# A change to a kernel

A Trainium2 kernel in raw Bass. Each change is traced through the code before it is run; then its result is given, and at the end why.

## The inputs

From the reference program:

~~~python
D_MODEL = 1024
BATCH = 1
SEQ = 512
DEPTH = 1
D_CONV = D_MODEL
CONV_A_WIDTH = 31
D_RNN = 1536
N_RNN_HEADS = 16
RNN_HEAD_DIM = D_RNN // N_RNN_HEADS
CONV_B_WIDTH = 4
LRU_C = 8.0
D_FF = 4 * D_MODEL
EPS = 1e-6
SPLITS = (D_CONV, D_CONV, D_RNN, D_RNN, D_MODEL, D_MODEL)
D_IN = sum(SPLITS)
DEPTH_2 = 2
N_A_LAYERS = DEPTH_2 // 2
N_B_LAYERS = DEPTH_2 - N_A_LAYERS
HGRN_EXPAND = 128
HGRN_HEADS = D_MODEL // HGRN_EXPAND
HGRN_DK = HGRN_EXPAND
HGRN_DV = D_MODEL // HGRN_HEADS
HGRN_CHUNK = 64
MLA_HEADS = 16
MLA_NOPE = 128
MLA_ROPE = 64
MLA_V = 128
MLA_Q_LORA = 256
MLA_KV_LORA = 256
ROPE_THETA = 10000.0
QBLOCK = 128
D_FF_2 = 4 * D_MODEL
_drawn_inputs = setup_inputs
def setup_inputs(seed=0):
    out = dict(first_inputs(seed))
    for name, value in second_inputs(seed + 1).items():
        if name != "x":
            out[name + "_2"] = value
    return out
def setup_inputs(seed=0):
    import zlib
    import numpy as np
    out = dict(_drawn_inputs(seed))
    spreads = {}
    factors = {'g_mix': 4.281,
     'conv_a_b': 2.858,
     'ln_g': 5.279,
     'ln_b': 6.024,
     'b_rg_a': 8.0,
     'b_rg_x': 8.0,
     'g_mlp': 2.754,
     'hgrn_norm_2': 3.411,
     'hgrn_g_norm_2': 4.615,
     'mla_norm_2': 8.0,
     'mla_q_norm_2': 8.0,
     'kv_in_norm_2': 8.0,
     'kv_norm_2': 8.0,
     'final_norm_2': 8.806,
     'mlp_norm_2': 3.877}
    for name, (base, spread) in spreads.items():
        noise = np.random.default_rng([zlib.crc32(name.encode()), seed]).standard_normal(out[name].shape)
        drawn = base * np.exp(spread * noise) if base else spread * noise
        out[name] = __import__('jax').numpy.asarray(drawn.astype(out[name].dtype))
    for name, factor in factors.items():
        out[name] = (out[name] * factor).astype(out[name].dtype)
    return out
~~~

## The kernel

This version passes the check below. Parts that the changes do not touch are left out, as marked.

~~~python
from contextlib import ExitStack
import numpy as np
import concourse.bass as bass
from concourse import mybir
P = 128
T = 512
TB = T // P
D = 1024
KD = D // P
D_RNN = 1536
RT = D_RNN // P
TAPS_A = 31
TAPS_B = 4
HEADS_H = 8
HEADS_M = 16
# ... lines 16 to 46 left out
FIRST = {}
_at = 0
for _name, _n in CHUNKS:
    FIRST[_name] = _at
    _at += _n
N_CHUNKS = _at
MASK_COLUMNS = len(LEVELS) * 64 + P
BAND = [(0, 0), (1, 0), (0, 1), (1, 1), (2, 1), (1, 2), (2, 2)]
def build_program(nc, a, out):
    ctx = ExitStack()
    with ctx:
        top = [nc.sbuf_base + (-nc.sbuf_base) % 32]
        def place(name, shape, dt, at=None):
# ... lines 60 to 73 left out
        tmp, a_tmp = place("tmp", [P, 4, T], F32)
        rst, a_rst = place("rst", [P, 2, T], F32)
        X, _ = place("X", [P, KD, T], F32)
        XH, a_xh = place("XH", [P, KD, T], F32R)
        XL, _ = place("XL", [P, KD, T], F32R)
        S = top[0]
        TILE = T * 4
        x_tm, _ = place("x_tm", [P, TB, D], F32, S)
        CO, _ = place("CO", [P, KD, T], F32, S)
        LR, _ = place("LR", [P, 6, T], F32, S)
        MH, _ = place("MH", [P, KD, T], F32R, S)
        V, _ = place("V", [P, RT, T], F32, S + 8 * TILE)
        VGH, _ = place("VGH", [P, RT, T], F32R, S + 8 * TILE)
        G, _ = place("G", [P, RT, T], F32, S + 20 * TILE)
        VGL, _ = place("VGL", [P, RT, T], F32R, S + 20 * TILE)
        XBR_MORE = RT * 4 * 4
        XBR, _ = place("XBR", [P, RT, 4 + T], F32, S + 20 * TILE)
        SBG, _ = place("SBG", [P, KD, T], F32, S + 32 * TILE + XBR_MORE)
        ML, _ = place("ML", [P, KD, T], F32R, S + 32 * TILE + XBR_MORE)
        GA, _ = place("GA", [P, KD, T], F32, S + 40 * TILE + XBR_MORE)
        M, _ = place("M", [P, KD, T], F32, S + 40 * TILE + XBR_MORE)
        PAD = TAPS_A - 1
        UP, _ = place("UP", [P, 2, PAD + T], F32, a_tmp + 2 * TILE)
        VH, _ = place("VH", [P, 3, T], F32R, a_tmp)
        VL, _ = place("VL", [P, 3, T], F32R, a_tmp + 3 * TILE)
        assert a_rst == a_tmp + 4 * TILE
        at_end = S + 48 * TILE + XBR_MORE
        FH, _ = place("FH", [P, KD, T], F32R, S)
        FL, _ = place("FL", [P, KD, T], F32R, S + KD * TILE)
        base = S
        OH, _ = place("OH", [P, KD, T], F32R, base)
        OL, _ = place("OL", [P, KD, T], F32R, base + 8 * TILE)
# ... lines 106 to 119 left out
        HR, HZ, HQ, HK, HF, HGATE, HVF, HV, HE, HP, HQD, HKD, HEB, HSG, reset, HKT, HS, masks = made
        AH, _ = place("AH", [P, HEADS_M, T], F32R, a_xh)
        AL, _ = place("AL", [P, HEADS_M, T], F32R, S)
        base = S + 16 * TILE
        KN, _ = place("KN", [P, 4, T], F32, base)
        QN, _ = place("QN", [P, 4, T], F32, base + 4 * TILE)
        VT, _ = place("VT", [P, TB, 512], F32, base + 8 * TILE)
        TRIANGLE = TB * (TB + 1) // 2 * P
        PM, _ = place("PM", [P, 2, TRIANGLE], F32, base + 12 * TILE)
        PT, _ = place("PT", [P, TRIANGLE], F32, base + 17 * TILE)
        QR, _ = place("QR", [P, 4, T], F32, base + 20 * TILE)
        KR, _ = place("KR", [P, T], F32, base + 24 * TILE)
# ... lines 132 to 135 left out
        CKH, _ = place("CKH", [P, 2, T], F32R, base + 28 * TILE)
        CKL, _ = place("CKL", [P, 2, T], F32R, base + 30 * TILE)
        CQH, _ = place("CQH", [P, 2, T], F32R, a_tmp)
        CQL, _ = place("CQL", [P, 2, T], F32R, a_tmp + 2 * TILE)
        CQ, _ = place("CQ", [P, 8, T], F32, S + 8 * TILE)
        CK, _ = place("CK", [P, 8, T], F32, S)
        XH2, _ = place("XH2", [P, KD, T], F32R, base)
        XL2, _ = place("XL2", [P, KD, T], F32R, base + 8 * TILE)
# ... lines 144 to 146 left out
        ps = ctx.enter_context(nc.psum_tensor("ps", [P, 8, T], F32))
# ... lines 148 to 150 left out
        halves = sem("halves")
# ... lines 152 to 159 left out
        def s_(name):
            if name not in S_:
                S_[name] = sem(name)
            return S_[name]
# ... lines 164 to 171 left out
        def att(name, value):
            return s_(taken_over[name][0]), value + taken_over[name][1]
# ... lines 174 to 193 left out
        def sig(n, what):
            return s_(kind_of[n] + "_" + what)
        def at(n, what, value):
            stages = kinds[kind_of[n]]
            return sig(n, what), value + sum(signals(m, what) for m in stages[:stages.index(n)])
        def half_at(c, j=1):
            return 2 * c + (5 + j)
        def col(name, k=0, n=1):
            return vec[:, COLUMN[name] + k:COLUMN[name] + k + n]
# ... lines 203 to 214 left out
        class Count:
# ... lines 216 to 221 left out
            def wait(self, value=None):
                self.eng.wait_ge(self.sem, self.at if value is None else value)
        def inverse_act(act, n, width, dst=None):
            act.activation(rst[:, 0], ps[:, 7], ACT.Ln, bias=col("eps"), scale=1.0 / width).then_inc(sig(n, "ln"), 1)
            act.wait_ge(*at(n, "ln", 1))
            act.activation(rst[:, 1] if dst is None else dst, rst[:, 0], ACT.Exp, scale=-0.5)\
                .then_inc(sig(n, "inv"), 1)
        def norm_act(act, n, ready, split=True, first=None):
            for k in range(KD):
                act.wait_ge(*ready(k))
                if k >= 4:
                    act.wait_ge(*at(n, "mean", k - 3))
                act.activation(tmp[:, k % 4], X[:, k], ACT.Square).then_inc(sig(n, "sq"), 1)
            if first is not None:
# ... lines 236 to 238 left out
            if split:
                for k in range(KD):
                    act.wait_ge(*at(n, "t", k + 1))
                    act.activation(XH[:, k], tmp[:, 2 + k % 2], ACT.Copy).then_inc(sig(n, "hi"), 1)
        def norm_pe(pe, n):
            for k in range(KD):
                pe.wait_ge(*at(n, "sq", k + 1))
                pe.matmul(ps[:, 7], ones[:], tmp[:, k % 4], start=k == 0, stop=k == KD - 1)\
                    .then_inc(sig(n, "mean"), 1)
        def norm_dve(dve, n, gain, off=0, split=True, invert=True):
            if invert:
                dve.wait_ge(*at(n, "inv", 1))
            for k in range(KD + 1):
                if k < KD:
                    if split and k >= 2:
                        dve.wait_ge(*at(n, "lo", k - 1))
                    dve.scalar_tensor_tensor(tmp[:, 2 + k % 2] if split else X[:, k], X[:, k],
                                             col(gain, off + k), rst[:, 1], ALU.mult, ALU.mult)\
                        .then_inc(sig(n, "t"), 1)
                if split and k >= 1:
# ... lines 259 to 294 stand in the diff
        block = ctx.enter_context(nc.Block())
        @block.sync
        def _(sp):
            sp.dma_start(ident[:], a["ident"]).then_inc(ident_in, 16)
            for h in range(2):
                cols = slice(h * 512, h * 512 + 512)
                sp.dma_start(x_tm[:, :, cols], a["x"][:, :, cols].rearrange("b (t p) d -> p (b t) d", p=P)).then_inc(x_in[h], 16)
            sp.dma_start(vec[:], a["vectors"]).then_inc(consts_in, 16)
# ... lines 303 to 305 left out
            def load8(c, s, w, col0, row0=0, waited=False):
# ... lines 307 to 309 left out
                for h in range(2):
                    sp.dma_start(v[:, 4 * h:4 * h + 4],
                                 w[bass.ds(row0 + 512 * h, 512), bass.ds(col0, 256)]
                                 .rearrange("(k p) n -> p k n", p=P)).then_inc(raw_in[s], 16)
            def load1(c, s, w, col0, kt):
                slot_free(c)
                v = raw[:, s, 0:kt * P].rearrange("p (k n) -> p k n", k=kt)
                for h in range(2):
                    sp.dma_start(v[:, h * kt // 2:(h + 1) * kt // 2],
                                 w[h * kt * P // 2:(h + 1) * kt * P // 2, bass.ds(col0, P)]
# ... lines 320 to 335 left out
            with sp.Fori(0, 4) as i:
# ... lines 337 to 357 left out
                sp.sem_inc(raw_in[0], 32)
                slot_free(2 * i + c + 1)
                sp.sem_inc(s_("slot_seen"), 1)
# ... lines 361 to 448 left out
        def _(act):
            def split_hi(c, s):
                act.wait_ge(raw_in[s], 16 * (c - s) + 32)
                act.wait_ge(halves, 2 * c + 2)
                act.activation(w_hi[:, s], raw[:, s], ACT.Copy).then_inc(hi_done, 1)
# ... lines 454 to 474 left out
            with act.Fori(0, 4) as i:
                for j in range(4):
                    act.wait_ge(halves, half_at(2 * i + c + j // 2, j % 2))
# ... lines 478 to 485 left out
            def gelu_act(g):
                for j in range(3):
# ... lines 488 to 490 left out
                    act.activation(ps[:, 4 + j], G[:, 3 * g + j], ACT.Square).then_inc(s_("gb_zz"), 1)
# ... lines 492 to 500 left out
            act.activation(rst[:, 1], ps[:, 7], ACT.Copy, scale=1.0 / D).then_inc(s_("mu_done"), 1)
            for k in range(KD):
# ... lines 503 to 505 left out
                act.activation(tmp[:, k % 4], CO[:, k], ACT.Square).then_inc(s_("xc_sq"), 1)
            c = FIRST["sa"]
            act.wait_ge(s_("u_done"), KD)
            for i in range(2):
                for j in range(4):
                    act.wait_ge(halves, half_at(2 * i + c + j // 2, j % 2))
# ... lines 512 to 518 left out
                if i == 0:
# ... lines 520 to 523 left out
                    act.activation(rst[:, 1], rst[:, 0], ACT.Exp, scale=-0.5).then_inc(s_("ln_inv"), 1)
                    for k in range(KD):
# ... lines 526 to 528 left out
                        act.activation(tmp[:, k % 4], CO[:, k], ACT.Sigmoid, bias=col("ln_b", k)).then_inc(s_("ln_sg"), 1)
            act.wait_ge(halves, half_at(c + 3))
            for k in range(KD):
                act.wait_ge(s_("ln_u"), k + 1)
                act.activation(XH[:, k], CO[:, k], ACT.Copy).then_inc(s_("uh_done"), 1)
# ... lines 534 to 536 left out
            with act.Fori(0, 4) as i:
                act.wait_ge(halves, half_at(2 * i + c))
# ... lines 539 to 545 left out
                split_hi(2 * i + c + 2, 0)
                for j in range(3):
                    act.wait_ge(s_("lru_r"), 3 * i + j + 1)
                    act.wait_ge(s_("lru_iv"), 3 * i + j + 1)
                    act.activation(LR[:, 3 + j], LR[:, j], ACT.Tanh, scale=small[:, bass.ds(3 * i + 60 + j, 1)])\
                        .then_inc(s_("lru_t"), 1)
                for j in range(3):
                    act.wait_ge(s_("lru_t"), 3 * i + j + 1)
                    act.activation(LR[:, j], LR[:, j], ACT.Exp, scale=small[:, bass.ds(3 * i + 24 + j, 1)])\
                        .then_inc(s_("lru_e"), 1)
                for j in range(3):
                    act.activation(LR[:, 3 + j], LR[:, 3 + j], ACT.Sqrt, scale=-1.0).then_inc(s_("lru_s"), 1)
                split_hi(2 * i + c + 3, 1)
            c = FIRST["bo"]
            with act.Fori(0, 2) as i:
                for j in range(4):
                    act.wait_ge(s_("m_done"), 4 * i + j + 5)
# ... lines 563 to 577 stand in the diff
                            act.activation(FH[:, bass.ds(4 * i + j, 1)], tmp[:, j % 2:j % 2 + 1], ACT.Square)\
# ... lines 579 to 603 stand in the diff
                act.wait_ge(s_("f_sums"), n + 1)
                act.activation(rst[:, n], ps[:, 7] if n == 0 else rst[:, 1], ACT.Ln, bias=col("eps"), scale=1.0 / D)\
                    .then_inc(s_("f_ln"), 1)
                act.wait_ge(s_("f_ln"), n + 1)
                act.activation(rst[:, n], rst[:, n], ACT.Exp, scale=-0.5).then_inc(s_("f_r"), 1)
            c = FIRST["hg"]
            def gates_act(h, before=True):
                act.wait_ge(s_("h_q0"), h + 1)
                act.activation(HSG[:, 0], HZ[:], ACT.Sigmoid).then_inc(s_("hq_sg"), 1)
                act.wait_ge(s_("h_f0"), h + 1)
                act.activation(HF[:], HF[:], ACT.Sigmoid).then_inc(s_("hf_sg"), 1)
                split_hi(2 * h + c + 2, 0)
# ... lines 616 to 618 left out
            def decays_act(h, n):
# ... lines 620 to 628 left out
                split_hi(2 * h + c + 3, 1)
            def values_act(h, n):
                act.wait_ge(s_("h_vt"), h + 1)
                act.activation(HV[:, n].rearrange("p b v -> p (b v)"), ps[:, 3], ACT.Copy).then_inc(s_("h_v"), 1)
            def head_act(h, n, more=True):
# ... lines 634 to 637 left out
                act.activation(HKT[:].rearrange("p b d -> p (b d)"), ps[:, 7, 0:384], ACT.Copy).then_inc(s_("h_kt_c"), 1)
# ... lines 639 to 641 left out
                act.activation(tmp[:, 0], ps[:, 6], ACT.Square).then_inc(s_("h_sq"), 1)
# ... lines 643 to 645 left out
                act.activation(rst[:, 0], ps[:, 7], ACT.Ln, bias=col("eps"), scale=1.0 / P).then_inc(s_("h_ms"), 1)
                act.wait_ge(s_("h_ms"), h + 2)
                act.activation(rst[:, 1], rst[:, 0], ACT.Exp, scale=-0.5).then_inc(s_("h_inv"), 1)
                act.wait_ge(s_("h_t2"), h + 1)
                act.activation(OH[:, bass.ds(h, 1)], tmp[:, 1:2], ACT.Copy).then_inc(s_("oh_done"), 1)
            act.sem_inc(s_("h_ms"), 1)
            gates_act(0)
            decays_act(0, 0)
            values_act(0, 0)
            with act.Fori(0, HEADS_H // 2 - 1) as i:
                for n in range(2):
# ... lines 657 to 678 stand in the diff
                    act.activation(W[:, 4 + k], W[:, k], ACT.Square).then_inc(sig(n, "sq"), 1)
            def small_rest(n, W, hi):
                act.wait_ge(*at(n, "mean", 1))
                inverse_act(act, n, LORA, W[:, 6])
                for k in range(2):
                    act.wait_ge(*at(n, "t", k + 1))
                    act.activation(hi[:, k], W[:, 2 + k], ACT.Copy).then_inc(sig(n, "hi"), 1)
            small_squares("cq", CQ)
            split_hi(c + 4, 0)
            small_rest("cq", CQ, CQH)
            small_squares("ckv", CK)
            split_hi(c + 5, 1)
            small_rest("ckv", CK, CKH)
            c = FIRST["att"]
            act.sem_inc(att("a_exp", 0)[0], 4)
            act.sem_inc(att("a_ptc", 0)[0], 2)
            with act.Fori(0, 4) as i:
                for h in range(4):
                    act.wait_ge(halves, half_at(2 * i + c, 0))
                    act.activation(QN[:, h], ps[:, h], ACT.Copy).then_inc(att("qn_done", 0)[0], 1)
                for h in range(2):
                    act.wait_ge(halves, half_at(2 * i + c, 1))
                    act.activation(QR[:, 2 + h], ps[:, 4 + h], ACT.Copy).then_inc(att("qr_raw", 0)[0], 1)
                split_hi(2 * i + c + 2, 0)
                for h in range(4):
                    act.wait_ge(halves, half_at(2 * i + c + 1, 0))
                    act.activation(KN[:, h], ps[:, h], ACT.Copy).then_inc(att("kn_done", 0)[0], 1)
                for b in range(TB):
                    act.wait_ge(halves, half_at(2 * i + c + 1, 1))
                    act.activation(VT[:, b], ps[:, 4 + b], ACT.Copy).then_inc(att("vt_done", 0)[0], 1)
                split_hi(2 * i + c + 3, 1)
                def exps(h):
                    for b in range(TB):
                        act.wait_ge(*att("a_nmax", 16 * i + 4 * h + b + 1))
                        act.wait_ge(*att("a_pt", 16 * i + 4 * h + b + 1))
                        act.activation(PM[:, h % 2, rows(b)], ps[:, b, 0:(b + 1) * P], ACT.Exp,
                                       bias=small[:, 100 + b:101 + b], scale=SCALE,
                                       accum_out=small[:, 104 + b:105 + b]).then_inc(att("a_exp", 0)[0], 1)
                def turned(h):
                    for b in range(TB):
                        act.wait_ge(*att("a_pt", 16 * i + 4 * h + b + 9))
                        act.wait_ge(*att("a_pv", 4 * i + h + 1))
                        act.activation(PT[:, rows(b)], ps[:, 4 + b % 2, 0:(b + 1) * P], ACT.Copy).then_inc(att("a_ptc", 0)[0], 1)
                def out_hi(h):
                    act.wait_ge(*att("a_pv", 4 * i + h + 2))
                    act.activation(AH[:, bass.ds(4 * i + h, 1)], ps[:, 6:7], ACT.Copy).then_inc(att("ah_done", 0)[0], 1)
                exps(0)
                for h in range(4):
                    if h < 3:
# ... lines 728 to 744 stand in the diff
            act.wait_ge(s_("y_inv"), 1)
            act.activation(small[:, 100:104], small[:, 96:100], ACT.Exp, scale=-0.5).then_inc(s_("y_inv"), 1)
            act.wait_ge(s_("y_inv"), 2)
            for n in range(0, 2 * TB, 2):
                act.wait_ge(s_("y_turned"), n + 1)
                act.activation(y_half(n), ps[:, Y_BANKS[n]], ACT.Copy, scale=small[:, 100 + n % TB:101 + n % TB])\
                    .then_inc(s_("y_act"), 1)
        @block.vector
        def _(dve):
# ... lines 754 to 759 left out
            lam.put(dve.tensor_scalar(nl, col("lam", 0, 12), -1.0, None, ALU.mult))
            lam.wait()
            lam.put(dve.tensor_tensor(ab, nl, col("lam", 0, 12), ALU.max))
# ... lines 763 to 765 left out
            lc.put(dve.tensor_scalar(sm, e, 2.0, None, ALU.add))
# ... lines 767 to 774 left out
            for n in range(15, 1, -2):
                lc.wait()
                lc.put(dve.scalar_tensor_tensor(rr, rr, 1.0 / n, sm, ALU.add, ALU.mult))
            lc.wait()
            lc.put(dve.scalar_tensor_tensor(rr, rr, 1.0, zz, ALU.add, ALU.mult))
            lc.put(dve.tensor_scalar(nl, nl, 0.0, -4.0, ALU.max, ALU.mult))
            lc.wait()
            dve.scalar_tensor_tensor(ch, rr, -8.0, nl, ALU.mult, ALU.add).then_inc(s_("ch_done"), 1)
            dve.wait_ge(s_("ch_done"), 1)
            dve.tensor_scalar(e, ch, 2.0, None, ALU.mult).then_inc(s_("ch_done"), 1)
            dve.wait_ge(*at("n_mix", "lo", KD))
# ... lines 786 to 789 left out
            def conv_a(i):
# ... lines 791 to 795 left out
                for tap in range(TAPS_A):
                    for n in range(2):
# ... lines 798 to 801 left out
                        if tap == 0:
                            dve.wait_ge(s_("u_done"), 2 * i + n + 1)
                            dve.tensor_scalar(acc, src, w, dcol("conv_a_b", 2 * i + n), ALU.mult, ALU.add).then_inc(cs, 1)
                        elif tap == 1:
                            dve.tensor_scalar(acc, src, w, None, ALU.mult).then_inc(cs, 1)
                        else:
                            dve.wait_ge(cs, base + 2 * (tap - 2) + n + 1)
                            dve.scalar_tensor_tensor(dst, src, w, acc, ALU.mult, ALU.add).then_inc(cs, 1)
                for n in range(2):
                    t = bass.ds(2 * i + n, 1)
                    dve.wait_ge(cs, base + 2 * (TAPS_A - 1) + n + 1)
                    dve.tensor_tensor(CO[:, t], ps[:, 4 + n:5 + n], tmp[:, n:n + 1], ALU.add).then_inc(cs, 1)
# ... lines 814 to 816 left out
            for i in range(3):
                for k in range(TAPS_B):
                    for j in range(4):
# ... lines 820 to 825 left out
                        if k == 0:
# ... lines 827 to 829 left out
                            dve.tensor_scalar(acc, src, w, col("conv_b_b", t), ALU.mult, ALU.add).then_inc(part, 1)
# ... lines 831 to 852 left out
            for k in range(KD):
                dve.tensor_tensor(CO[:, k], CO[:, k], rst[:, 1], ALU.subtract).then_inc(s_("xc_done"), 1)
# ... lines 855 to 871 left out
            def gate_input(i):
                for j in range(3):
                    dve.tensor_scalar(VH[:, j:j + 1], V[:, bass.ds(3 * i + j, 1)], 1.0, None, ALU.mult).then_inc(s_("vh_done"), 1)
                for j in range(3):
                    dve.wait_ge(s_("vh_done"), 3 * i + j + 1)
                    dve.tensor_tensor(VL[:, j:j + 1], V[:, bass.ds(3 * i + j, 1)], VH[:, j:j + 1].bitcast(F32),
                                      ALU.subtract).then_inc(s_("vl_done"), 1)
            dve.sem_inc(s_("lru_done"), 3)
            dve.sem_inc(s_("ma_done"), 2)
            dve.wait_ge(s_("ln_u"), KD)
            gate_input(0)
            for k in range(KD):
                dve.wait_ge(s_("uh_done"), k + 1)
                dve.tensor_tensor(XL[:, k], CO[:, k], XH[:, k].bitcast(F32), ALU.subtract).then_inc(s_("ul_done"), 1)
            def group(i, last=False):
                tiles = [(j, bass.ds(3 * i + j, 1), 3 * i + j + 1) for j in range(3)]
                dve.wait_ge(halves, half_at(2 * i + c))
# ... lines 889 to 894 left out
                for j in range(2):
                    dve.wait_ge(halves, half_at(2 * i + c + 1, j))
                    m = M[:, bass.ds(2 * i + j, 1)]
                    dve.tensor_tensor(m, m, ps[:, 6 + j:7 + j], ALU.mult).then_inc(s_("ma_done"), 1)
                for j, t, n in tiles:
                    dve.wait_ge(s_("lru_e"), n)
                    dve.wait_ge(s_("lru_s"), n)
                    dve.scalar_tensor_tensor(LR[:, 3 + j], LR[:, j], 1.0, LR[:, 3 + j], ALU.add, ALU.mult)\
# ... lines 903 to 910 left out
                for j, t, n in tiles:
                    dve.wait_ge(s_("lru_b"), n)
                    v = V[:, t].rearrange("p a t -> p (a t)")
                    dve.tensor_tensor_scan(v, LR[:, j], v, 0.0, ALU.mult, ALU.add).then_inc(s_("lru_done"), 1)
# ... lines 915 to 920 left out
                for j, t, n in tiles:
                    dve.wait_ge(s_("vg_hi"), n)
                    dve.tensor_tensor(VGL[:, t], G[:, t], VGH[:, t].bitcast(F32), ALU.subtract).then_inc(s_("vg_lo"), 1)
# ... lines 924 to 927 left out
            dve.sem_inc(s_("m_done"), 4)
            dve.sem_inc(s_("yb_evac"), 4)
            c = FIRST["bo"]
            with dve.Fori(0, 2) as i:
                for j in range(4):
                    t = bass.ds(4 * i + j, 1)
                    dve.wait_ge(halves, half_at(4 * i + c + j))
                    dve.tensor_tensor(SBG[:, t], ps[:, BO_BANKS[j]:BO_BANKS[j] + 1], SBG[:, t], ALU.mult)\
                        .then_inc(s_("yb_evac"), 1)
                    dve.wait_ge(s_("yb_evac"), 4 * i + j + 5)
# ... lines 938 to 955 stand in the diff
                            t, t2 = tmp[:, j % 2:j % 2 + 1], tmp[:, 2 + j % 2:3 + j % 2]
                            dve.wait_ge(halves, half_at(8 * q + 2 * i + c + j // 2, j % 2))
                            dve.wait_ge(*at(n, "fl", f + 3))
                            dve.scalar_tensor_tensor(t, ps[:, j:j + 1], 0.0, rst[:, 1:2], ALU.max, ALU.mult)\
                                .then_inc(sig(n, "t"), 1)
                            dve.wait_ge(*at(n, "t", f + 5))
                            dve.tensor_tensor(t2, t, t, ALU.mult).then_inc(sig(n, "sq"), 1)
                            dve.wait_ge(*at(n, "sq", f + 1))
# ... lines 964 to 1001 stand in the diff
                            mk[:, 0:7 * 64].rearrange("p (l c t) -> p l c t", l=7, c=1).to_broadcast([P, 7, TB, 64]))\
                .then_inc(s_("h_ready"), 1)
            dve.tensor_copy(masks[:, 7 * 256:9 * 256].rearrange("p (c t) -> p c t", c=TB),
                            mk[:, 7 * 64:MASK_COLUMNS].rearrange("p (c t) -> p c t", c=1).to_broadcast([P, TB, P]))\
                .then_inc(s_("h_ready"), 1)
            dve.wait_ge(s_("lb_done"), 1)
            dve.tensor_scalar(small[:, 112:120], small[:, 88:96], -1.0, 1.0, ALU.mult, ALU.add).then_inc(s_("h_ready"), 1)
            fr = chain
            dve.wait_ge(s_("f_r"), 1)
            dve.wait_ge(s_("f_mm"), 2)
            fr.put(dve.tensor_tensor(rst[:, 1], ps[:, 6], rst[:, 0], ALU.mult))
            fr.wait()
            dve.tensor_tensor(rst[:, 1], rst[:, 1], rst[:, 0], ALU.mult).then_inc(s_("f_sums"), 1)
            dve.wait_ge(s_("f_r"), 2)
            fr.put(dve.tensor_tensor(HR[:], rst[:, 0], rst[:, 1], ALU.mult))
            fr.wait()
            dve.wait_ge(s_("h_ready"), 4)
            c = FIRST["hg"]
            def gates_dve(h):
                dve.wait_ge(halves, half_at(2 * h + c, 1))
                dve.tensor_tensor(HZ[:], ps[:, 0], HR[:], ALU.mult).then_inc(s_("h_q0"), 1)
                dve.tensor_tensor(HF[:], ps[:, 1], HR[:], ALU.mult).then_inc(s_("h_f0"), 1)
            def levels_dve(h):
                for l in range(len(LEVELS) + 1):
# ... lines 1026 to 1028 left out
                    dve.sem_inc(s_("h_g_seen"), 1)
                    if l == 0:
                        dve.copy_predicated(HP[:], masks[:, 7 * 256:9 * 256], ps[:, 6]).then_inc(s_("h_g_free"), 1)
                    else:
                        m = LEVELS[l - 1]
                        dve.copy_predicated(
                            HP[:].rearrange("p (g u t) -> p g u t", u=2, t=m)[:, :, 1],
                            masks[:, (l - 1) * 256:l * 256].rearrange("p (g t) -> p g t", t=m),
                            ps[:, 4 + (l - 1) % 2, 0:256].rearrange("p (g t) -> p g t", t=m)).then_inc(s_("h_g_free"), 1)
            def decays_dve(h, n):
# ... lines 1039 to 1042 left out
                dve.tensor_scalar(HF[:], HF[:], small[:, bass.ds(h + 112, 1)], small[:, bass.ds(h + 88, 1)],
                                  ALU.mult, ALU.add).then_inc(hc, 1)
                dve.wait_ge(hc, 2 * h + 1)
                dve.tensor_scalar(HK[:], HF[:], -1.0, 1.0, ALU.mult, ALU.add).then_inc(hc, 1)
# ... lines 1047 to 1050 left out
                dve.tensor_tensor_scan(b, reset[:], b, 0.0, ALU.mult, ALU.add).then_inc(s_("h_scan"), 1)
# ... lines 1052 to 1056 left out
                for l, m in enumerate(LEVELS):
# ... lines 1058 to 1060 left out
                    dve.tensor_tensor(ev[:, :, 0], ref, bv[:, :, 0], ALU.subtract).then_inc(s_("h_arg"), 1)
                    dve.tensor_tensor(ev[:, :, 1], bv[:, :, 1], ref, ALU.subtract).then_inc(s_("h_arg"), 1)
            def rest_dve(h, n):
                dve.wait_ge(halves, half_at(2 * h + c + 1, 1))
# ... lines 1065 to 1079 left out
            def head_dve(h, n, more=True):
# ... lines 1081 to 1089 left out
                for b_ in range(3):
                    st = ps[:, 7, b_ * P:(b_ + 1) * P]
                    if b_ == 0:
                        dve.tensor_copy(HS[:, 0], st).then_inc(s_("h_s"), 1)
                    else:
                        dve.wait_ge(s_("h_s"), 3 * h + b_)
                        dve.scalar_tensor_tensor(HS[:, b_], HS[:, b_ - 1], HEB[:, n, b_ * P + P - 1:b_ * P + P], st,
                                                 ALU.mult, ALU.add).then_inc(s_("h_s"), 1)
# ... lines 1098 to 1100 left out
                dve.scalar_tensor_tensor(tmp[:, 1], ps[:, 6], col("hgrn_g_norm_2"), rst[:, 1], ALU.mult, ALU.mult)\
                    .then_inc(s_("h_t1"), 1)
                dve.wait_ge(s_("h_t1"), h + 2)
                dve.tensor_tensor(tmp[:, 1], tmp[:, 1], HGATE[:, n], ALU.mult).then_inc(s_("h_t2"), 1)
                dve.wait_ge(s_("oh_done"), h + 1)
                dve.tensor_tensor(OL[:, bass.ds(h, 1)], tmp[:, 1:2], OH[:, bass.ds(h, 1)].bitcast(F32), ALU.subtract)\
                    .then_inc(s_("ho_done"), 1)
            dve.sem_inc(s_("h_t1"), 1)
            gates_dve(0)
            decays_dve(0, 0)
            rest_dve(0, 0)
            decayed_dve(0, 0)
            chain.at += KD
            for k in range(KD):
                dve.scalar_tensor_tensor(X[:, k], X[:, k], col("g_final", k), rst[:, 0], ALU.mult, ALU.mult)\
                    .then_inc(chain.sem, 1)
            with dve.Fori(0, HEADS_H // 2 - 1) as i:
                for n in range(2):
# ... lines 1119 to 1130 stand in the diff
                for k in range(2):
                    dve.wait_ge(halves, ready[k])
                    dve.tensor_tensor(W[:, k], ps[:, bank + k], rst[:, 1], ALU.mult).then_inc(sig(n, "c"), 1)
            def small_norm_dve(n, W, gain, hi, lo):
                dve.wait_ge(*at(n, "inv", 1))
                for k in range(2):
                    dve.scalar_tensor_tensor(W[:, 2 + k], W[:, k], col(gain, k), W[:, 6], ALU.mult, ALU.mult)\
                        .then_inc(sig(n, "t"), 1)
                for k in range(2):
                    dve.wait_ge(*at(n, "hi", k + 1))
                    dve.tensor_tensor(lo[:, k], W[:, 2 + k], hi[:, k].bitcast(F32), ALU.subtract).then_inc(sig(n, "lo"), 1)
            small_copy("cq", CQ, 4, [half_at(c), half_at(c + 1)])
            small_copy("ckv", CK, 0, [half_at(c + 2, 0), half_at(c + 2, 1)])
            small_norm_dve("cq", CQ, "mla_q_norm_2", CQH, CQL)
            dve.wait_ge(halves, half_at(c + 3))
            dve.tensor_tensor(QR[:, 2], ps[:, 2], rst[:, 1], ALU.mult).then_inc(s_("kr_raw"), 1)
# ... lines 1147 to 1153 left out
            kc.put(dve.tensor_tensor(KR[:], KR[:], CK[:, 7], ALU.add))
            kc.wait()
            small_norm_dve("ckv", CK, "kv_norm_2", CKH, CKL)
            dve.wait_ge(*at("ckv", "lo", 2))
            dve.wait_ge(*at("cq", "lo", 2))
            dve.sem_inc(att("al_done", 0)[0], 1)
            with dve.Fori(0, 4) as i:
                for h in range(2):
                    dve.wait_ge(*att("qr_raw", 2 * i + h + 1))
                    dve.wait_ge(*att("qr_swap", 2 * i + h + 1))
                    dve.tensor_tensor(rst[:, 0], ps[:, 6 + h], sin_t[:], ALU.mult).then_inc(att("qr_a", 0)[0], 1)
                    dve.tensor_tensor(QR[:, h], QR[:, 2 + h], cos_t[:], ALU.mult).then_inc(att("qr_a", 0)[0], 1)
                    dve.wait_ge(*att("qr_a", 4 * i + 2 * h + 2))
                    dve.tensor_tensor(QR[:, h], QR[:, h], rst[:, 0], ALU.add).then_inc(att("qr_done", 0)[0], 1)
                    dve.wait_ge(*att("qr_done", 2 * i + h + 1))
                def row_max(h):
                    for b in range(TB):
# ... lines 1171 to 1173 left out
                        dve.tensor_tensor(dg, dg, neg_t[:], ALU.add).then_inc(att("a_mask", 0)[0], 1)
# ... lines 1175 to 1186 left out
                        dve.tensor_scalar(PM[:, h % 2, rows(b)], PM[:, h % 2, rows(b)], small[:, 108 + b:109 + b], None,
                                          ALU.mult).then_inc(att("a_pm", 0)[0], 1)
                row_max(0)
                scale_rows(0)
                for h in range(4):
                    if h < 3:
                        row_max(h + 1)
                        scale_rows(h + 1)
# ... lines 1195 to 1209 stand in the diff
                dve.tensor_scalar(y_half(n), ps[:, Y_BANKS[n]], small[:, 100 + n % TB:101 + n % TB], None, ALU.mult)\
                    .then_inc(s_("y_dve"), 1)
        @block.tensor
        def _(pe):
            pe.sem_inc(halves, 4)
            pe.wait_ge(ident_in, 16)
            for k in range(KD):
                pe.wait_ge(x_in[k // 4], 16)
# ... lines 1218 to 1222 left out
            def product(dst, his, los, xh, xl, start=True, stop=True):
                n = len(his)
                for k in range(n):
                    pe.matmul(dst, his[k], xh[k], start=start and k == 0, stop=False)
                    pe.matmul(dst, his[k], xl[k], start=False, stop=False)
                    mm = pe.matmul(dst, los[k], xh[k], start=False, stop=stop and k == n - 1)
                return mm
            def product_x(dst, his, los, xh, xl, start=True, stop=True):
                n = len(his)
                for k in range(n):
                    pe.matmul(dst, xh[k], his[k], start=start and k == 0, stop=False)
                    pe.matmul(dst, xh[k], los[k], start=False, stop=False)
                    mm = pe.matmul(dst, xl[k], his[k], start=False, stop=stop and k == n - 1)
# ... lines 1236 to 1240 left out
            def half8(s, n, bank, xh, xl):
                product(ps[:, bank], w8(w_hi, s, n), w8(w_lo, s, n), tiles(xh), tiles(xl)).then_inc(halves, 1)
            def pair(s, bank, xh, xl, ready=None):
                h = [w8(w_hi, s, n) for n in range(2)]
                l = [w8(w_lo, s, n) for n in range(2)]
                for k in range(KD):
                    if ready is not None:
                        pe.wait_ge(*ready(k))
                    for n in range(2):
# ... lines 1250 to 1253 left out
                        if k == KD - 1:
                            mm.then_inc(halves, 1)
# ... lines 1256 to 1278 left out
            for i in range(2):
# ... lines 1280 to 1284 left out
                if i == 0:
                    pe.wait_ge(s_("xc_add"), KD - 1)
                    pe.matmul(ps[:, 7], ones[:], rst[:, 0], start=True, stop=True).then_inc(s_("var_mm"), 1)
# ... lines 1288 to 1325 left out
            def mlp_pe(n, xh, xl):
                c = FIRST[n]
                def up(q, i, first=False):
                    for j in range(2):
                        chunk_in(8 * q + 2 * i + c + j)
                        pe.wait_ge(*at(n, "dn", 8 * q + 2 * j + 2))
                        pe.wait_ge(*at(n, "t", 8 * q + 4 * i + 2 * j + 2))
                        if first and j == 0:
                            pair(0, 0, xh, xl, lambda k: at("n_" + n, "lo", k + 1))
                            squares_pe(pe, "n_" + n)
                        else:
                            half8(j, 0, 2 * j, xh, xl)
                            half8(j, 1, 2 * j + 1, xh, xl)
# ... lines 1339 to 1447 left out
            one_tile(c, 0, 4, XH, XL, lambda k: at("n_mla", "lo", k + 1))
# ... lines 1449 to 1604 left out
~~~

## The check

Each version is built for the chip and then run in the instruction-level simulator with its race detector on. The run must end, and the outputs must be finite and agree with the reference within bounds. A version can fail by a data race, a semaphore race, a deadlock, NaN or inf, wrong values, a read of memory that it has not written, or a refusal by the build. The simulator fills memory that was never written with NaN and refuses most reads of bytes that still belong to an earlier tile. The race detector takes semaphore waits and drains, with what follows from them, as order. Queue order serves between TensorE's matmuls and transposes, except in the row-tile case below; on another engine it does not order a compute instruction's write after an earlier compute instruction's read, whatever the distance. It also counts as data races, when nothing orders them, two engines on one PSUM bank and 32-partition quadrant, reads included; two matmuls from different row tiles of one tiling mode into one bank and quadrant; and two Pool instructions in which different Q7 cores both read or both write the same 16 partitions, the cores being counted from each operand's start partition. A wait on an engine's compute instruction covers its earlier compute instructions. Most reads of SBUF or PSUM bytes last written under another tensor's name are refused, padding included.

## Change 1, to the kernel above

~~~diff
--- before.py
+++ after.py
@@ -259,36 +259,28 @@
                     dve.wait_ge(*at(n, "hi", k))
                     dve.tensor_tensor(XL[:, k - 1], tmp[:, 2 + (k - 1) % 2], XH[:, k - 1].bitcast(F32),
                                       ALU.subtract).then_inc(sig(n, "lo"), 1)
-        def scaled_act(act, n, ready, gain, off=0, xh=XH, split=None):
-            for k in range(KD):
-                if k == KD - 2 and split is not None:
-                    split()
-                act.wait_ge(*ready(k))
-                act.activation(xh[:, k], X[:, k], ACT.Copy, scale=col(gain, off + k)).then_inc(sig(n, "hi"), 1)
-        def squares_act(act, n, inverse=True):
-            for k in range(KD):
-                if k >= 4:
-                    act.wait_ge(*at(n, "add", k - 4 + (k == 4)))
-                act.activation(tmp[:, k % 4], X[:, k], ACT.Square).then_inc(sig(n, "sq"), 1)
-            if inverse:
-                rest_act(act, n)
+        def scaled_act(act, n, k, ready, gain, off=0, xh=XH):
+            act.wait_ge(*ready)
+            act.activation(xh[:, k], X[:, k], ACT.Copy, scale=col(gain, off + k)).then_inc(sig(n, "hi"), 1)
+        def square_act(act, n, k):
+            if k >= 4:
+                act.wait_ge(*at(n, "add", k - 4 + (k == 4)))
+            act.activation(tmp[:, k % 4], X[:, k], ACT.Square).then_inc(sig(n, "sq"), 1)
         def rest_act(act, n):
             act.wait_ge(*at(n, "mean", 1))
             inverse_act(act, n, D)
-        def scaled_dve(dve, n, gain, off=0, xh=XH, xl=XL):
-            for k in range(KD):
-                dve.wait_ge(*at(n, "hi", k + 1))
-                dve.scalar_tensor_tensor(xl[:, k], X[:, k], col(gain, off + k), xh[:, k].bitcast(F32), ALU.mult,
-                                         ALU.subtract).then_inc(sig(n, "lo"), 1)
-        def squares_dve(dve, n, inverse=True):
-            for k in range(1, KD):
-                dve.wait_ge(*at(n, "sq", k + 1))
-                if k >= 2:
-                    dve.wait_ge(*at(n, "add", k - 1))
-                dve.tensor_tensor(rst[:, 0], rst[:, 0] if k >= 2 else tmp[:, 0], tmp[:, k % 4], ALU.add)\
-                    .then_inc(sig(n, "add"), 1)
-            if inverse:
-                dve.wait_ge(*at(n, "inv", 1))
+        def scaled_dve(dve, n, k, gain, off=0, xh=XH, xl=XL):
+            dve.wait_ge(*at(n, "hi", k + 1))
+            dve.scalar_tensor_tensor(xl[:, k], X[:, k], col(gain, off + k), xh[:, k].bitcast(F32), ALU.mult,
+                                     ALU.subtract).then_inc(sig(n, "lo"), 1)
+        def square_dve(dve, n, k):
+            if k == 0:
+                return
+            dve.wait_ge(*at(n, "sq", k + 1))
+            if k >= 2:
+                dve.wait_ge(*at(n, "add", k - 1))
+            dve.tensor_tensor(rst[:, 0], rst[:, 0] if k >= 2 else tmp[:, 0], tmp[:, k % 4], ALU.add)\
+                .then_inc(sig(n, "add"), 1)
         def squares_pe(pe, n):
             pe.wait_ge(*at(n, "add", KD - 1))
             pe.matmul(ps[:, 7], ones[:], rst[:, 0], start=True, stop=True).then_inc(sig(n, "mean"), 1)
@@ -563,15 +555,17 @@
                     act.activation(MH[:, bass.ds(4 * i + j, 1)], M[:, bass.ds(4 * i + j, 1)], ACT.Copy)\
                         .then_inc(s_("mh_done"), 1)
                     split_hi(4 * i + c + j + 2, j % 2)
-            def ahead(c, n):
-                with act.Fori(0, n - 1) as i:
-                    for s in range(2):
-                        split_hi(2 * i + c + s + 2, s)
-                split_hi(c + 2 * n, 0)
-            ahead(FIRST["wo"], 2)
-            def mlp_act(n):
+            def sum_act(st, chunks, n, gain, off=0, xh=XH):
+                per = KD // chunks
+                for k in range(KD):
+                    if k % per == 0:
+                        split_hi(FIRST[st] + k // per + 2, k // per % 2)
+                    scaled_act(act, n, k, at(st, "x", k + 5), gain, off, xh)
+                    square_act(act, n, k)
+                rest_act(act, n)
+            def mlp_act(n, after):
                 c = FIRST[n]
-                with act.Fori(0, 4) as q:
+                def up(q):
                     with act.Fori(0, 2) as i:
                         for j in range(4):
                             act.wait_ge(*at(n, "t", 8 * q + 4 * i + j + 5))
@@ -579,25 +573,29 @@
                                 .then_inc(sig(n, "fh"), 1)
                             if j % 2:
                                 split_hi(8 * q + 2 * i + c + j // 2 + 2, j // 2)
+                with act.Fori(0, 3) as q:
+                    up(q)
                     with act.Fori(0, 2) as i:
                         for s in range(2):
                             split_hi(8 * q + 2 * i + c + 6 + s, s)
-            scaled_act(act, "n_mlp0", lambda k: at("wo", "x", k + 5), "g_mlp",
-                       split=lambda: split_hi(FIRST["wo"] + 5, 1))
-            squares_act(act, "n_mlp0")
+                up(3)
+                for k in range(KD):
+                    if k % 2 == 0 and c + 30 + k // 2 < N_CHUNKS:
+                        split_hi(c + 30 + k // 2, k // 2 % 2)
+                    after(k)
+            sum_act("wo", 4, "n_mlp0", "g_mlp")
             act.dma_start(HE[:, 0:2].rearrange("p l t -> p (l t)")[:, 0:MASK_COLUMNS], a["level_masks"])\
                 .then_inc(consts_in, 16)
             act.dma_start(reset[:], a["reset"]).then_inc(consts_in, 16)
-            mlp_act("mlp0")
-            act.wait_ge(s_("f_gain"), 1)
-            for k in range(KD):
+            act.wait_ge(s_("f_gain"), 2)
+            def after_mlp0(k):
                 act.wait_ge(*at("mlp0", "dn", 28 + k + 1))
                 act.activation(XH[:, k], X[:, k], ACT.Copy, scale=small[:, 48 + k:49 + k]).then_inc(sig("n_hg", "hi"), 1)
-            for k in range(KD):
                 if k >= 2:
                     act.wait_ge(s_("f_add"), max(2 * k - 4, 2))
                 act.activation(tmp[:, k % 2], X[:, k], ACT.Square).then_inc(s_("f_sq"), 1)
                 act.activation(tmp[:, 2 + k % 2], X[:, k], ACT.Square, scale=col("g_final", k)).then_inc(s_("f_sq"), 1)
+            mlp_act("mlp0", after_mlp0)
             act.wait_ge(s_("f_gain"), 2)
             act.activation(small[:, 88:96], small[:, 80:88], ACT.Sigmoid).then_inc(s_("lb_done"), 1)
             for n in range(2):
@@ -657,22 +655,21 @@
                     head_act(2 * i + n, n)
             head_act(6, 0)
             head_act(7, 1, more=False)
-            ahead(FIRST["hwo"], 2)
-            scaled_act(act, "n_mlp1", lambda k: at("hwo", "x", k + 5), "mlp_norm_2",
-                       split=lambda: split_hi(FIRST["hwo"] + 5, 1))
-            squares_act(act, "n_mlp1")
+            sum_act("hwo", 4, "n_mlp1", "mlp_norm_2")
             act.dma_start(cos_t[:], a["cos"]).then_inc(consts_in, 16)
             act.dma_start(sin_t[:], a["sin"]).then_inc(consts_in, 16)
             act.dma_start(swap_t[:], a["swap"]).then_inc(consts_in, 16)
             act.dma_start(neg_t[:], a["neg"]).then_inc(consts_in, 16)
-            mlp_act("mlp1")
+            def after_mlp1(k):
+                scaled_act(act, "n_mla", k, at("mlp1", "dn", 28 + k + 1), "mla_norm_2")
+                square_act(act, "n_kv", k)
+            mlp_act("mlp1", after_mlp1)
             c = FIRST["kvq"]
-            scaled_act(act, "n_mla", lambda k: at("mlp1", "dn", 28 + k + 1), "mla_norm_2")
-            squares_act(act, "n_kv", inverse=False)
+            for k in range(KD):
+                scaled_act(act, "n_kv", k, at("mlp1", "dn", 28 + k + 1), "kv_in_norm_2", 0, XH2)
             split_hi(c + 2, 0)
-            scaled_act(act, "n_kv", lambda k: at("mlp1", "dn", 28 + k + 1), "kv_in_norm_2", 0, XH2)
+            rest_act(act, "n_kv")
             split_hi(c + 3, 1)
-            rest_act(act, "n_kv")
             def small_squares(n, W):
                 for k in range(2):
                     act.wait_ge(*at(n, "c", k + 1))
@@ -728,17 +725,14 @@
                         exps(h + 1)
                     turned(h)
                     out_hi(h)
-            ahead(FIRST["mwo"], 4)
-            scaled_act(act, "n_mlp2", lambda k: at("mwo", "x", k + 5), "mlp_norm_2", 8, XH2,
-                       split=lambda: split_hi(FIRST["mwo"] + 9, 1))
-            squares_act(act, "n_mlp2")
-            mlp_act("mlp2")
-            for k in range(KD):
+            sum_act("mwo", 8, "n_mlp2", "mlp_norm_2", 8, XH2)
+            def after_mlp2(k):
                 act.wait_ge(*at("mlp2", "dn", 28 + k + 1))
                 if k >= 4:
                     act.wait_ge(s_("y_add"), max(k - 4, 1))
                 act.activation(tmp[:, k % 4], X[:, k], ACT.Square).then_inc(s_("y_sq"), 1)
                 act.activation(X[:, k], X[:, k], ACT.Copy, scale=col("final_norm_2", k)).then_inc(s_("y_gain"), 1)
+            mlp_act("mlp2", after_mlp2)
             act.wait_ge(s_("y_mean"), 1)
             act.activation(small[:, 96:100], ps[:, 7, 0:TB], ACT.Ln, bias=col("eps"), scale=1.0 / D)\
                 .then_inc(s_("y_inv"), 1)
@@ -938,18 +932,21 @@
                     dve.tensor_tensor(M[:, t], M[:, t], SBG[:, t], ALU.add).then_inc(s_("m_done"), 1)
                     dve.wait_ge(s_("mh_done"), 4 * i + j + 1)
                     dve.tensor_tensor(ML[:, t], M[:, t], MH[:, t].bitcast(F32), ALU.subtract).then_inc(s_("ml_done"), 1)
-            def residual(n, c, per, banks_free):
+            def residual(n, c, per, banks_free, m, after):
                 xs = sig(n, "x")
                 dve.wait_ge(*banks_free)
                 dve.sem_inc(xs, 4)
-                with dve.Fori(0, 2) as i:
-                    for j in range(4):
-                        dve.wait_ge(halves, half_at(2 * i + c + j // 2, j % 2) if per == 2 else half_at(4 * i + c + j))
-                        dve.tensor_tensor(X[:, bass.ds(4 * i + j, 1)], X[:, bass.ds(4 * i + j, 1)], ps[:, j:j + 1], ALU.add)\
-                            .then_inc(xs, 1)
-            def mlp_dve(n):
+                for k in range(KD):
+                    dve.wait_ge(halves, half_at(c + k // 2, k % 2) if per == 2 else half_at(c + k))
+                    dve.tensor_tensor(X[:, k], X[:, k], ps[:, k % 4], ALU.add).then_inc(xs, 1)
+                    if k in (5, 7):
+                        dve.sem_inc(sig(m, "dn"), 2)
+                    if k:
+                        after(k - 1)
+                after(KD - 1)
+            def mlp_dve(n, after):
                 c = FIRST[n]
-                with dve.Fori(0, 4) as q:
+                def up(q):
                     with dve.Fori(0, 2) as i:
                         for j in range(4):
                             f = 8 * q + 4 * i + j
@@ -964,38 +961,49 @@
                             dve.wait_ge(*at(n, "fh", f + 1))
                             dve.tensor_tensor(FL[:, bass.ds(4 * i + j, 1)], t2, FH[:, bass.ds(4 * i + j, 1)].bitcast(F32),
                                               ALU.subtract).then_inc(sig(n, "fl"), 1)
+                with dve.Fori(0, 3) as q:
+                    up(q)
                     with dve.Fori(0, 2) as i:
                         for j in range(4):
                             dve.wait_ge(halves, half_at(8 * q + 2 * i + c + 4 + j // 2, j % 2))
                             dve.tensor_tensor(X[:, bass.ds(4 * i + j, 1)], X[:, bass.ds(4 * i + j, 1)], ps[:, j:j + 1],
                                               ALU.add).then_inc(sig(n, "dn"), 1)
-            def scaled(n, gain, off=0, xh=XH, xl=XL):
+                up(3)
+                for k in range(KD):
+                    dve.wait_ge(halves, half_at(c + 28 + k // 2, k % 2))
+                    dve.tensor_tensor(X[:, k], X[:, k], ps[:, k % 4], ALU.add).then_inc(sig(n, "dn"), 1)
+                    if k:
+                        after(k - 1)
+                after(KD - 1)
+            def sum_scaled(st, per, banks_free, n, gain, off=0, xh=XH, xl=XL):
                 m = n[2:]
                 dve.sem_inc(sig(m, "fl"), 4)
-                dve.sem_inc(sig(m, "dn"), 4)
                 dve.sem_inc(sig(m, "t"), 4)
-                scaled_dve(dve, n, gain, off, xh, xl)
-                squares_dve(dve, n)
-            residual("wo", FIRST["wo"], 2, (s_("yb_evac"), 4 + KD))
-            scaled("n_mlp0", "g_mlp")
-            mlp_dve("mlp0")
+                def after(k):
+                    scaled_dve(dve, n, k, gain, off, xh, xl)
+                    square_dve(dve, n, k)
+                residual(st, FIRST[st], per, banks_free, m, after)
+                dve.wait_ge(*at(n, "inv", 1))
+            sum_scaled("wo", 2, (s_("yb_evac"), 4 + KD), "n_mlp0", "g_mlp")
             dve.tensor_tensor(small[:, 48:56], col("g_final", 0, 8), col("hgrn_norm_2", 0, 8), ALU.mult)\
                 .then_inc(s_("f_gain"), 1)
             dve.tensor_tensor(small[:, 80:88], col("hgrn_lb_logits_2", 0, 8), col("hgrn_lb_logits_2", 8, 8), ALU.subtract)\
                 .then_inc(s_("f_gain"), 1)
-            dve.memset(HP[:], 0.0).then_inc(s_("h_ready"), 1)
-            dve.wait_ge(s_("f_gain"), 1)
-            for k in range(KD):
+            def after_mlp0(k):
                 dve.wait_ge(*at("n_hg", "hi", k + 1))
                 dve.scalar_tensor_tensor(XL[:, k], X[:, k], small[:, 48 + k:49 + k], XH[:, k].bitcast(F32), ALU.mult,
                                          ALU.subtract).then_inc(sig("n_hg", "lo"), 1)
-            for k in range(1, KD):
+                if k == 0:
+                    return
                 for n, acc in enumerate((HZ, HF)):
                     dve.wait_ge(s_("f_sq"), 2 * k + n + 1)
                     if k >= 2:
                         dve.wait_ge(s_("f_add"), 2 * (k - 2) + n + 1)
                     dve.tensor_tensor(acc[:], acc[:] if k >= 2 else tmp[:, 2 * n], tmp[:, 2 * n + k % 2], ALU.add)\
                         .then_inc(s_("f_add"), 1)
+            dve.wait_ge(s_("f_gain"), 1)
+            mlp_dve("mlp0", after_mlp0)
+            dve.memset(HP[:], 0.0).then_inc(s_("h_ready"), 1)
             dve.wait_ge(consts_in, 32 + 32)
             mk = HE[:, 0:2].rearrange("p l t -> p (l t)")
             dve.tensor_copy(masks[:, 0:7 * 256].rearrange("p (l c t) -> p l c t", l=7, c=TB),
@@ -1119,12 +1127,13 @@
                     head_dve(2 * i + n, n)
             head_dve(6, 0)
             head_dve(7, 1, more=False)
-            residual("hwo", FIRST["hwo"], 2, (s_("ho_done"), HEADS_H))
-            scaled("n_mlp1", "mlp_norm_2")
-            mlp_dve("mlp1")
-            scaled_dve(dve, "n_mla", "mla_norm_2")
-            squares_dve(dve, "n_kv", inverse=False)
-            scaled_dve(dve, "n_kv", "kv_in_norm_2", 0, XH2, XL2)
+            sum_scaled("hwo", 2, (s_("ho_done"), HEADS_H), "n_mlp1", "mlp_norm_2")
+            def after_mlp1(k):
+                scaled_dve(dve, "n_mla", k, "mla_norm_2")
+                square_dve(dve, "n_kv", k)
+            mlp_dve("mlp1", after_mlp1)
+            for k in range(KD):
+                scaled_dve(dve, "n_kv", k, "kv_in_norm_2", 0, XH2, XL2)
             dve.wait_ge(*at("n_kv", "inv", 1))
             c = FIRST["kvq"]
             def small_copy(n, W, bank, ready):
@@ -1195,15 +1204,16 @@
                     dve.wait_ge(*att("ah_done", 4 * i + h + 1))
                     dve.tensor_tensor(AL[:, bass.ds(4 * i + h, 1)], ps[:, 6:7], AH[:, bass.ds(4 * i + h, 1)].bitcast(F32),
                                       ALU.subtract).then_inc(att("al_done", 0)[0], 1)
-            residual("mwo", FIRST["mwo"], 1, att("al_done", 1 + HEADS_M))
-            scaled("n_mlp2", "mlp_norm_2", 8, XH2, XL2)
-            mlp_dve("mlp2")
-            for k in range(1, KD):
+            sum_scaled("mwo", 1, att("al_done", 1 + HEADS_M), "n_mlp2", "mlp_norm_2", 8, XH2, XL2)
+            def after_mlp2(k):
+                if k == 0:
+                    return
                 dve.wait_ge(s_("y_sq"), k + 1)
                 if k >= 2:
                     dve.wait_ge(s_("y_add"), k - 1)
                 dve.tensor_tensor(rst[:, 0], rst[:, 0] if k >= 2 else tmp[:, 0], tmp[:, k % 4], ALU.add)\
                     .then_inc(s_("y_add"), 1)
+            mlp_dve("mlp2", after_mlp2)
             dve.wait_ge(s_("y_inv"), 2)
             for n in range(1, 2 * TB, 2):
                 dve.wait_ge(s_("y_turned"), n + 1)
~~~

### Trace

1. Hunks.
- H1: the four helpers become per-k.
- H2, Scalar: `ahead` goes; `sum_act` interleaves `split_hi`, the hi copy (XH/XH2) and the Square (`tmp`); `mlp_act` peels q=3.
- H3: `after_mlp0` runs inside that peeled loop; `f_gain` wait 2 moves ahead of it.
- H4, H5: the same for hwo, mlp1, mwo, mlp2; kvq splits reordered.
- H6, Vector: `residual` unrolled, with `sem_inc(sig(m,"dn"), 2)` at k=5, 7.
- H7: `mlp_dve` peeled; `sum_scaled` drops the dn pre-increment of 4; `after_mlp0` writes XL, HZ, HF; the HP memset moves.
- H8, H9: `after_mlp1`, `after_mlp2`.

2. Split sequence. Old wo: `ahead(c,2)` gave c+2, c+3, c+4, then c+5 through `split`. New: per=2, k=0,2,4,6 give c+2..c+5, slots 0,1,0,1. For mwo per=1 gives c+2..c+9. In the MLP, q=3 gave 24+2i+c+6+s = c+30..c+33; the peeled loop gives c+30+k//2 with slot k//2%2, the same list. The `N_CHUNKS` guard drops splits past the end for mlp2; the chunk table is left out.

3. Can the splits deadlock? `split_hi(c+2)` waits `halves >= 2c+6` = `half_at(c,1)`, chunk c finished. At k=2, `split_hi(c+3)` needs chunk c+1 finished, which needs the earlier split c+1 only. x at k+5 needs Vector's add k, which needs `half_at(c+k//2,k%2)`. Vector's add k follows `after(k-2)`, needing Scalar hi k-1 and sq k-1, issued in Scalar iteration k-2. At k=6, `split_hi(c+5)` needs chunk c+3, whose split was at k=2. No cycle among the printed lines. The low-half splitter is left out.

4. PSUM banks at MLP start. `up` waits `dn >= 8q+2j+2`: 2 for banks 0,1 and 4 for banks 2,3. Vector now increments 2 after adding k=5 (banks 0,1 via k=4,5) and 2 after k=7. `sem_inc` is sequencer-only; the Trainium skill, PSUM — Partial Sum Buffer, states such an increment can fire before the engine instruction completes. For j=0, `pair` waits `lo k+1` per k. `lo 1` comes from `after(0)`, issued after add 1, long before add 4. So the first matmul into bank 0 is held against the add of k=4 only by `dn >= 2`. That `sem_inc` follows `after(3)` and add 4, `after(3)`'s waits, then add 5. The waits executed before it: in iteration 5, only `halves`; in iteration 4, `after(3)`: hi 4, sq 4, add 2. hi 4 is `scaled_act` k=3, which waited x 8, add k=3. Thus the completion known at the first `sem_inc` reaches add 3, not add 4 or add 5.

5. Is bank 0 closed otherwise? The matmul of `pair` at k=0, n=0 writes `ps[:, 0]` with prior waits `chunk_in(c)`, `dn 2`, `t 2`, `lo 1`. `t` is pre-incremented by 4 before `residual`. `lo 1` covers add 0 and add 1. `chunk_in(c_mlp)` is left out; it concerns the split of chunk wo+4. On Scalar that is `split_hi(c+4)` at k=4, issued before `scaled_act` k=4 waits x 9; prior knowledge is x 8 (add 3) and, from `square_act` k=3, nothing. So Scalar's split covers add 3 only. The low half is on an engine not printed; Vector's printed residual holds no such split, so it cannot come after Vector's add 4 there. TensorE program order helps for the producers (chunks c+2, c+3 wrote banks 0..3), not for Vector's reads. Add 4 reads `ps[:, 0]` and add 5 reads `ps[:, 1]`; `pair` writes banks 0 and 1. The only link is the sequencer `sem_inc`.

6. How did the old code close it? The dn pre-increment of 4 came after the whole residual loop, also by `sem_inc`, and `lo 1` came from `scaled_dve` issued after all eight adds; a wait on it covers the earlier adds on Vector. That cover is gone, since `lo 1` now sits between add 1 and add 2. The check takes semaphore waits and drains as order, and a wait on an engine's compute instruction covers its earlier compute instructions; a `sem_inc` is not a datapath instruction with a completion. Add 5 issues and the increment follows at once, so TensorE, idle after chunk c+3 or soon after, can start writing bank 0 or 1 while add 5 still reads bank 1. Timing: TensorE finishes chunk c+3 well after add 5 in a likely schedule, but no wait states that order: chunk c+3 into banks 2,3 waits, at most, on x for adds 2,3. This is an unordered Vector read against a TensorE write of the same bank.

7. Banks 2,3 (j=1): by then TensorE has waited `lo 8` in `pair`, from `after(7)`, issued after add 7. Covered.

8. `tmp` and `rst` in `sum_act`. `square_act` k reads `X[:, k]` after the x wait of `scaled_act`. At k=4 it waits add 1 (reads `tmp[:,0]`, `tmp[:,1]`), k=5 add 1, k=7 add 3. These slots are closed. For wo, XH writes now start after add 0; XH's readers preceded wo's matmuls on TensorE, covered by `halves`.

9. Peeled MLP, `after_mlp0`. XH[:, k] is written after `dn 28+k+1`: 4+24+k+1 is add k of q=3, correct. All up matmuls reading XH precede the down matmuls of q=3. `tmp` was last read by the `fl` subtracts of q=3, earlier on Vector than that add. HZ and HF are written from `after(1)`, issued after add 2, while TensorE still reads FH and FL for chunks c+29..c+31; their placement lines (106 to 119) are left out, so an overlap cannot be judged. The HP memset moved later, before the other `h_ready` increments; `h_ready >= 4` is unchanged.

10. `after_mlp1`, `after_mlp2`. `square_dve` writes `rst[:,0]`; `mlp_dve` reads only `rst[:,1]`. In `after_mlp2` the copy into `X[:, k]` follows the Square on the same engine as before. XH2 overlaps `S+16*TILE` upward, outside FH and FL (0..16 tiles). In mwo, XH2 is written after add k, behind `al_done`. In kvq, `split_hi(c+2)` now follows the XH2 copies, which need only `dn`; no cycle is visible.

11. Weighing. The ranking fault is steps 4 to 6: at the start of mlp0, TensorE's `pair` writes banks 0 and 1 ordered against Vector's adds k=4 and k=5 only by a sequencer increment. It lies in the wait graph on every schedule and is met at the first changed stage. A semaphore race on dn, or an HZ/HF overlap, would come later or is only possible. The forecast is a data race on PSUM.

Verdict before the run: it fails with a data race (chance of passing: 30 in 100).

### Result

The version failed with a data race.

~~~text
PsumBankConflict: PSUM bank conflict (core 0): PE WRITE(ps) and the earlier DVE READ(ps) both use PSUM bank 0, partitions 0-31, and nothing orders them: the earlier instruction is DVE instruction #585 and engine PE is only synchronized with DVE instructions through #584.
Prior Instruction I-4945 : DVE TensorTensor wait:S[halves]>=97 out=[dt.float32@X_58_set+2048:[[4096, 128], [1, 512]]] in=[dt.float32@X_58_set+2048:[[4096, 128], [1, 512]], dt.float32@ps_set:[[4096, 128], [1, 512]]] op=AluOpType.add  update:S[sum_x]++1
Current Instruction I-8466 :  PE Matmult wait:S[scaled_lo]>=1 out=[dt.float32@ps_set:[[4096, 128], [1, 512]]] in=[dt.float32r@XH_59_set:[[4096, 128], [1, 512]], dt.float32r@w_hi_50_set:[[4096, 128], [1, 128]]] start_tensor_calc=True stop_tensor_calc=False tile_size=(128, 128) tile_position=(0, 0) 
~~~

## Trying a fix

Steps 4 to 6 found this fault. DVE #585 is wo's add k=4 reading bank 0; #584, the k=2 square sum behind `after(3)`'s `add` wait, is the last that `dn` vouches for. PE's matmul shows only `scaled_lo`>=1. Each `sem_inc` on `dn` needs its own add's completion, in all three stages.

~~~diff
--- before.py
+++ after.py
@@ -941,4 +941,5 @@
                     dve.tensor_tensor(X[:, k], X[:, k], ps[:, k % 4], ALU.add).then_inc(xs, 1)
                     if k in (5, 7):
+                        dve.wait_ge(*at(n, "x", k + 5))
                         dve.sem_inc(sig(m, "dn"), 2)
                     if k:
~~~

With the pre-increment of 4, add k brings `x` to k + 5, so waits for 10 and 12 precede the two `dn` increments and cover banks 0 to 3. The adds are already issued, so no cycle arises; no count or space changes. `residual` serves wo, hwo and mwo alike. The remaining risk is a hidden fault in the peeled loops: the placement of `HZ` and `HF`, or the reordered kvq splits against left-out TensorE lines. Chance of passing: 77 in 100.

The patched version passed the check.

The run confirms that the added wait closes the conflict; the patched version was not run on a chip. It cures the fault and keeps the interleaving, but Vector now waits out adds 5 and 7 before `after(4)` and `after(6)`. "Each `sem_inc` on `dn` needs its own add's completion" overstates: by step 7, `lo 8` already covers banks 2 and 3, so the wait at k=7 is more order than needed. The calls of `up` that set `first` are left out; the message shows `pair`'s `lo` wait in mlp0 only.

## Why change 1 failed

The check's rule decides the case: two engines on one PSUM bank and quadrant need a wait or a drain between them. Before the change, `scaled_dve` issued each `lo` after all eight adds, so `pair`'s first `lo` wait covered every read.

The order is missing on a chip too. The Trainium skill, PSUM — Partial Sum Buffer, says an overlap there raises `PSUM_COLLISION` and mostly corrupts the read; whether the timing overlaps is not run.

The trace in hindsight. Steps 4 to 6 decided it.

Step 3 is inexact at k=2, where `after(0)` waits hi 1 but no sq; its conclusion of no cycle stands. Step 1 is inexact on `f_gain`: the wait for 1 becomes a wait for 2 ahead of `mlp_act`, and the later wait for 2 stays where it was. Step 5 rested in part on left-out lines (`chunk_in`, the low-half splitter); the message confirms that they do not cover add 4.

The patched version keeps the HZ/HF writes of step 9 and the split order of steps 2 and 3, so in the simulator those doubts close. The possible second faults of step 11 did not show.

To carry over. When a reordering moves a completion signal (here `lo 1`) ahead of PSUM reads it used to cover, list again what guards each bank's next matmul. A bare `sem_inc` releases a bank by itself only if a wait or a drain that covers the last reader's completion precedes it.
